# A change to a kernel

A Trainium2 kernel in Tile. Each change is traced through the code before it is run; then its result is given, and at the end why.

## The inputs

From the reference program:

~~~python
D_MODEL = 1024
BATCH = 1
SEQ = 2048
DEPTH = 1
CTX_LEN = 256
GRID_W = 64
CHUNK = 128
ROWS_PER_CHUNK = CHUNK // GRID_W
GM_HEADS = 8
GM_HEAD_DIM = 128
GM_WIDTH = GM_HEADS * GM_HEAD_DIM
SSD_HEADS = 16
SSD_HEAD_DIM = 64
SSD_WIDTH = SSD_HEADS * SSD_HEAD_DIM
SSD_STATE = 128
SSD_GROUPS = 2
SSD_HPG = SSD_HEADS // SSD_GROUPS
SSD_CONV = 5
SSD_CHUNK = 128
CONV_CH = SSD_WIDTH + 2 * SSD_GROUPS * SSD_STATE
SSD_IN_WIDTH = SSD_WIDTH + CONV_CH + 2 * SSD_HEADS
MIX_WIDTH = GM_WIDTH + SSD_WIDTH
IN_WIDTH = 2 * GM_WIDTH + SSD_IN_WIDTH
FFN_HIDDEN = -(-8 * D_MODEL // (3 * 256)) * 256
N_MOD = 6
EPS = 1e-6
kernel_name = "hybrid_gmlp_ssd_dit_block"
_first_inputs = setup_inputs
_narrow_inputs = setup_inputs
~~~

The reference program's inputs, by name, type and shape:

~~~text
x: float32 [1, 2048, 1024]
c: float32 [1, 1024]
ctx: float32 [1, 256, 1024]
c_ctx: float32 [1024]
w_ada: float32 [1, 1024, 6144]
b_ada: float32 [1, 6144]
norm1_w: float32 [1, 1024]
w_in: float32 [1, 1024, 4640]
gm_norm_w: float32 [1, 1024]
gm_ws: float32 [1, 8, 128, 128]
gm_bs: float32 [1, 8, 128]
conv_w: float32 [1, 5, 1536]
conv_b: float32 [1, 1536]
ssd_A_log: float32 [1, 2, 16]
ssd_dt_bias: float32 [1, 2, 16]
ssd_D: float32 [1, 16]
ssd_norm_w: float32 [1, 1024]
w_out: float32 [1, 2048, 1024]
norm2_w: float32 [1, 1024]
ffn_w13: float32 [1, 1024, 5632]
ffn_w2: float32 [1, 2816, 1024]
final_norm_w: float32 [1024]
~~~

## The kernel

This version passes the check below. Parts that the changes do not touch are left out, as marked.

~~~python
from contextlib import ExitStack
import concourse.bass as bass
import concourse.tile as tile
from concourse import bass_utils, mybir
from concourse._compat import with_exitstack
F32 = mybir.dt.float32
F32R = mybir.dt.float32r
I32 = mybir.dt.int32
AF = mybir.ActivationFunctionType
ALU = mybir.AluOpType
PSUM = bass.MemoryType.PSUM
P = 128
D = 1024
KT = D // P
SEQ = 2048
CTX = 256
NCH = SEQ // P
NCC = CTX // P
TB = 512
BLK = 1024
NH = 16
HD = 64
STR_P = (1, 2, 6, 5, 7, 3, 4)
AQ = {p: i for i, p in enumerate(STR_P)}
WQ = {6: 0, 5: 1, 7: 2, 3: 3}
NT2 = 18
NW4 = 5
NHL = 9
NTMA = 14
NREC = 2
NX = 8
PRE = 3
NWP = 6
SIDE = 2.74
ADA0 = 4
NSK = 2
MOD1 = (1, 0, 1, 1, 0, 1, 1, 1)
XBC_ORDER = (8, 10, 9, 11, 0, 1, 2, 3, 4, 5, 6, 7)
HID = 2816
NJ = HID // P
EPS = 1e-6
GELU_C = 0.7978845608028654
GELU_A = 0.044715
U_XBC = 0
U_U = U_XBC + 12
U_V = U_U + 8
U_Z = U_V + 8
U_O = U_Z + 8
U_F = U_O + 16
N_UNITS = U_F + 3 * NJ
V_BADA = 0
V_N1 = 48
V_N2 = 56
V_FN = 64
V_SN = 72
V_GN = 80
V_CB = 88
V_CW = 100
V_N = V_CW + 60
C_LE = 0
C_GT = 128
C_GE = 256
C_LT = 384
C_ID = 512
C_N = 640
R_X = 0
R_B = 512
R_C = 640
R_WF = 768
R_WB = 896
R_N = 1024
@with_exitstack
def kernel_body(ctx: ExitStack, tc: tile.TileContext, xT, ctxp, cc, crow, wad1, wad2, vecs, rows,
                             gmb, wall, wdt, gmw, csts, outT, dbg=None):
    nc = tc.nc
    V, S, G, PE, DMA = nc.vector, nc.scalar, nc.gpsimd, nc.tensor, nc.sync
    keep = ctx.enter_context(tc.tile_pool(name="keep", bufs=1))
    pjs = ctx.enter_context(ExitStack())
    wp = pjs.enter_context(tc.tile_pool(name="wp", bufs=NWP))
    ws = pjs.enter_context(tc.tile_pool(name="ws", bufs=2))
    ap_ = pjs.enter_context(tc.tile_pool(name="act", bufs=16))
    xi = pjs.enter_context(tc.tile_pool(name="xin", bufs=NX))
    sp = pjs.enter_context(tc.tile_pool(name="sml", bufs=8))
    psm = ctx.enter_context(tc.tile_pool(name="psm", bufs=4, space=PSUM))
    pss = ctx.enter_context(tc.tile_pool(name="pss", bufs=4, space=PSUM))
    mix = ctx.enter_context(ExitStack())
    cst = mix.enter_context(tc.tile_pool(name="cst", bufs=1))
    tpa = mix.enter_context(tc.tile_pool(name="tmpa", bufs=NTMA))
    def tma():
        return tpa.tile([P, 520], F32, name="tma", tag="tma")
    tmp = tma
    def xin():
        return xi.tile([P, 520], F32, name="xin", tag="xin")
    def sml():
        return sp.tile([P, 64], F32, name="sml", tag="sml")
    def mmp():
        return psm.tile([P, TB], F32, name="mmp", tag="mmp")
    def smp():
        return pss.tile([P, TB], F32, name="smp", tag="smp")
    def actt():
        return ap_.tile([P, 2, TB], F32R, name="actt", tag="actt")
    def bc(ap, n):
        return ap.broadcast_to(list(ap.shape[:-1]) + [n])
    rec = [[tc.dram_tile([4 if i < 4 else 2, P, R_N], F32, name=f"rec{i}{g}") for g in range(2)] for i in range(5)]
    fscr = [tc.dram_tile([1, 4 * 32 * P], F32, name=f"fscr{i}") for i in range(4)]
    hscr = [tc.dram_tile([P, D], F32, name=f"hscr{i}") for i in range(NCH)]
# ... lines 107 to 115 left out
    cc_sb = keep.tile([P, KT, 2], F32, name="cc_sb")
    DMA.dma_start(cc_sb, cc)
    vec = keep.tile([P, V_N], F32, name="vec")
    ident = keep.tile([P, P], F32, name="ident")
    ones = keep.tile([P, P], F32, name="ones")
    V.memset(ones, 1.0)
    eps_t = keep.tile([P, 1], F32, name="eps_t")
    V.memset(eps_t, EPS)
    m_sb = keep.tile([P, 48, 2], F32, name="m_sb")
    a1 = keep.tile([P, KT, 2], F32, name="a1")
    a2 = keep.tile([P, KT], F32, name="a2")
    sc_t = keep.tile([P, KT, 2], F32, name="sc_t")
    S.activation(sc_t, cc_sb, AF.Tanh, scale=0.5)
    V.scalar_tensor_tensor(out=sc_t, in0=sc_t, scalar=1.0, in1=cc_sb, op0=ALU.add, op1=ALU.mult)
    def ada_load(n):
        for _ in range(n):
            w = actt().bitcast(F32).rearrange("p a b -> p (a b)")
            DMA.dma_start(w, wad1[len(ada_w)])
            ada_w.append(w)
    def ada_mm(nb, rs):
        pr = mmp()
        for k in range(KT):
            PE.matmul(pr[0:2, :], lhsT=sc_t[:, k, :], rhs=ada_w[nb * 4 + k // 2][:, (k % 2) * TB:(k % 2 + 1) * TB], start=(k == 0), stop=(k == KT - 1))
        r = tmp()
        V.tensor_scalar(out=r[0:2, :TB], in0=pr[0:2, :], scalar1=0.5, scalar2=None, op0=ALU.mult)
        rs.append(r)
    def ada_fin(rs):
        pt = smp()
        for i in range(16):
            PE.transpose(out=pt[:, 2 * i:2 * i + 2], in_=rs[i // 4][0:2, (i % 4) * P:(i % 4 + 1) * P], identity=ident[0:2, 0:2])
        V.tensor_tensor(out=m_sb[:, 0:16, :], in0=pt[:, :32].rearrange("p (a b) -> p a b", b=2),
                        in1=bc(vec[:, V_BADA:V_BADA + 16].rearrange("p (a o) -> p a o", o=1), 2), op=ALU.add)
    def ada_rest(mk):
        sb = []
        for i in range(2):
            r, t = mk()[:, :TB], mk()[:, :TB]
            DMA.dma_start(r, crow[:, i * TB:(i + 1) * TB].broadcast_to([P, TB]))
            S.activation(t, r, AF.Tanh, scale=0.5)
            V.scalar_tensor_tensor(out=r, in0=t, scalar=1.0, in1=r, op0=ALU.add, op1=ALU.mult)
            sb.append(r)
        mr = keep.tile([P, 32, 2], F32, name="mr")
        for i in range(32):
# ... lines 158 to 163 left out
        V.tensor_tensor(out=m_sb[:, 16:48, 0], in0=mr[:, :, 0], in1=mr[:, :, 1], op=ALU.add)
        V.tensor_tensor(out=m_sb[:, 16:48, 0], in0=m_sb[:, 16:48, 0], in1=vec[:, V_BADA + 16:V_BADA + 48], op=ALU.add)
        V.scalar_tensor_tensor(out=a2, in0=m_sb[:, 32:40, 0], scalar=1.0, in1=vec[:, V_N2:V_N2 + 8], op0=ALU.add, op1=ALU.mult)
# ... lines 167 to 173 left out
    def unit(u):
        assert order[upos[1]] == u
        upos[1] += 1
        while upos[0] < min(len(order), upos[1] + PRE):
            fifo.append(load_unit(order[upos[0]]))
            upos[0] += 1
        return fifo.pop(0)
    def load_unit(u):
        st = ws.tile([P, D], F32, name="ws", tag="ws")
        DMA.dma_start(st, wall[u])
        hi = wp.tile([P, D], F32R, name="whi", tag="whi")
        lo = wp.tile([P, D], F32R, name="wlo", tag="wlo")
        S.copy(hi, st)
        V.tensor_tensor(out=lo, in0=st, in1=hi.bitcast(F32), op=ALU.subtract)
        return hi, lo
    def mm3(ps, terms, late=False):
        n = len(terms)
        if late:
            for i, (lh, ll, rh, rl) in enumerate(terms):
                PE.matmul(ps, lhsT=lh, rhs=rh, start=(i == 0), stop=False)
                PE.matmul(ps, lhsT=ll, rhs=rh, start=False, stop=False)
            for i, (lh, ll, rh, rl) in enumerate(terms):
                PE.matmul(ps, lhsT=lh, rhs=rl, start=False, stop=(i == n - 1))
            return
        for i, (lh, ll, rh, rl) in enumerate(terms):
            PE.matmul(ps, lhsT=lh, rhs=rh, start=(i == 0), stop=False)
            PE.matmul(ps, lhsT=lh, rhs=rl, start=False, stop=False)
            PE.matmul(ps, lhsT=ll, rhs=rh, start=False, stop=(i == n - 1))
    def newton(ms, w):
        y = sml()[:, :w]
        yi = y.bitcast(I32)
        a = sml()[:, :w]
        V.tensor_scalar(out=yi, in0=ms.bitcast(I32), scalar1=1, scalar2=None, op0=ALU.arith_shift_right)
        V.tensor_scalar(out=yi, in0=yi, scalar1=-1, scalar2=0x5F3759DF, op0=ALU.mult, op1=ALU.add)
        for _ in range(3):
            V.tensor_tensor(out=a, in0=y, in1=y, op=ALU.mult)
            V.scalar_tensor_tensor(out=a, in0=a, scalar=-0.5, in1=ms, op0=ALU.mult, op1=ALU.mult)
            V.scalar_tensor_tensor(out=y, in0=a, scalar=1.5, in1=y, op0=ALU.add, op1=ALU.mult)
        return y
    def rstd_of(ps, n, mk):
        rb, t = mk(), mk()
        S.activation(rb[:, :n], ps[:, :n], AF.Ln, scale=1.0 / D, bias=eps_t)
        S.activation(rb[:, :n], rb[:, :n], AF.Exp, scale=-0.5)
        V.scalar_tensor_tensor(out=t[:, :n], in0=rb[:, :n], scalar=-0.5 / D, in1=rb[:, :n], op0=ALU.mult, op1=ALU.mult)
        V.scalar_tensor_tensor(out=t[:, :n], in0=ps[:, :n], scalar=EPS * D, in1=t[:, :n], op0=ALU.add, op1=ALU.mult)
        V.scalar_tensor_tensor(out=rb[:, :n], in0=t[:, :n], scalar=1.5, in1=rb[:, :n], op0=ALU.add, op1=ALU.mult)
        return rb
    def sq_acc(acc, x, mk, eng=V):
        sq = mk()
        S.activation(sq[:, :TB], x, AF.Square)
        if acc is None:
            return sq
        eng.tensor_tensor(out=acc[:, :TB], in0=acc[:, :TB], in1=sq[:, :TB], op=ALU.add)
        return acc
    def rstd_store(acc, dst, mk):
        ps = smp()
        PE.matmul(ps, lhsT=ones, rhs=acc[:, :TB], start=True, stop=True)
        rb = rstd_of(ps, TB, mk)
        DMA.dma_start(dst, rb[0:1, :TB])
    def stats_x(tb, mk):
        acc = None
        for k in range(KT):
            t = mk()
            DMA.dma_start(t[:, :TB], xT[k * P:(k + 1) * P, tb * TB:(tb + 1) * TB])
            acc = sq_acc(acc, t[:, :TB], mk)
            yield
        yield
        rstd_store(acc, rscr[tb], mk)
        yield
    def load_rb(src, mk):
        rb = mk()
        DMA.dma_start(rb[:, :TB], src.broadcast_to([P, TB]))
        return rb
    def modulate(xt, rb, dst, eng, a, sh):
        xt, rb = xt[:, :TB], rb[:, :TB]
        hi, lo = dst[:, 0, :], dst[:, 1, :]
        if eng is V:
            V.scalar_tensor_tensor(out=xt, in0=xt, scalar=a, in1=rb, op0=ALU.mult, op1=ALU.mult)
            S.activation(hi, xt, AF.Identity, bias=sh)
            V.scalar_tensor_tensor(out=lo, in0=xt, scalar=sh, in1=hi.bitcast(F32), op0=ALU.add, op1=ALU.subtract)
        else:
            G.tensor_tensor(out=xt, in0=xt, in1=rb, op=ALU.mult)
            S.activation(hi, xt, AF.Identity, scale=a, bias=sh)
            G.tensor_scalar(out=xt, in0=xt, scalar1=a, scalar2=sh, op0=ALU.mult, op1=ALU.add)
            V.tensor_tensor(out=lo, in0=xt, in1=hi.bitcast(F32), op=ALU.subtract)
    def load_h1(tb, rb):
        hs = []
        for k in range(KT):
            t = xin()
            DMA.dma_start(t[:, :TB], xT[k * P:(k + 1) * P, tb * TB:(tb + 1) * TB])
            h = actt()
            modulate(t, rb, h, (G, V)[MOD1[k]], a1[:, k, 0:1], m_sb[:, k, 0:1])
            hs.append(h)
        return hs
    def sum_sq(xs, n, eng=V):
        acc = None
        for x in xs:
            sq = tma()
            S.activation(sq[:, :n], x, AF.Square)
            if acc is not None:
                eng.tensor_tensor(out=acc[:, :n], in0=acc[:, :n], in1=sq[:, :n], op=ALU.add)
            else:
                acc = sq
        ps = smp()
        PE.matmul(ps[:, :n], lhsT=ones, rhs=acc[:, :n], start=True, stop=True)
        return rstd_of(ps, n, tma)
    NX2 = CTX + 2
    ada_w, ada_r = [], []
    ada_load(ADA0)
    x2s = []
    for k in range(KT):
        t = xin()
        DMA.dma_start(t[:, :TB], xT[k * P:(k + 1) * P, 2 * TB:3 * TB])
        x2s.append(t[:, :TB])
    ada_load(16 - ADA0)
    DMA.dma_start(vec, vecs)
    DMA.dma_start(ident, csts[:, C_ID:C_ID + P])
    xcs = []
    for i in range(KT // 2):
        t = wp.tile([P, D], F32R, name="wlo", tag="wlo").bitcast(F32)
        DMA.dma_start(t[:, :2 * NX2], ctxp[i])
        xcs.append(t[:, :2 * NX2])
    x3t = [wp.tile([P, D], F32R, name="whi", tag="whi").bitcast(F32) for _ in range(4)]
    x3s = [x3t[k // 2][:, (k % 2) * TB:(k % 2 + 1) * TB] for k in range(KT)]
    def first_units():
        fifo.append(load_unit(order[upos[0]]))
        upos[0] += 1
    def load_x3():
        for k in range(KT):
            DMA.dma_start(x3s[k], xT[k * P:(k + 1) * P, 3 * TB:4 * TB])
    def scale(xs, rb, n, eng):
        for x in xs:
            eng.tensor_tensor(out=x, in0=x, in1=rb[:, :n], op=ALU.mult)
    ada_mm(0, ada_r)
    rb2 = sum_sq(x2s, TB)
    scale(x2s, rb2, TB, V)
    ada_mm(1, ada_r)
    ada_mm(2, ada_r)
    first_units()
    load_x3()
    first_units()
    rbc = sum_sq([t[:, i * NX2:(i + 1) * NX2] for t in xcs for i in range(2)], NX2)
    ada_mm(3, ada_r)
    ada_fin(ada_r)
    V.scalar_tensor_tensor(
        out=a1, in0=m_sb[:, 8:16, :], scalar=1.0,
        in1=bc(vec[:, V_N1:V_N1 + 8].rearrange("p (a o) -> p a o", o=1), 2), op0=ALU.add, op1=ALU.mult)
    cw = cst.tile([P, 12, 6], F32, name="cw")
    V.tensor_scalar(out=cw[:, :, 0:5], in0=vec[:, V_CW:V_CW + 60].rearrange("p (a b) -> p a b", b=5),
                    scalar1=0.5, scalar2=None, op0=ALU.mult)
    V.tensor_scalar(out=cw[:, :, 5], in0=vec[:, V_CB:V_CB + 12], scalar1=0.5, scalar2=None, op0=ALU.mult)
    masks = cst.tile([P, C_ID], F32, name="masks")
    DMA.dma_start(masks, csts[:, 0:C_ID])
    row = cst.tile([P, 80], F32, name="row")
    DMA.dma_start(row, rows.broadcast_to([P, 80]))
    wd2 = cst.tile([P, KT + 1, 2, 32], F32R, name="wd2")
    wd2f = wd2.rearrange("p a b c -> p (a b c)")
    wd = tma()[:, :(KT + 1) * 32]
    G.memset(wd[:, KT * 32:], 0.0)
    DMA.dma_start(wd[:, :KT * 32], wdt)
    wd = wd.rearrange("p (a c) -> p a c", c=32)
    S.copy(wd2[:, :, 0, :], wd)
    V.tensor_tensor(out=wd2[:, :, 1, :], in0=wd, in1=wd2[:, :, 0, :].bitcast(F32), op=ALU.subtract)
    sel = cst.tile([64, 32], F32, name="sel")
    V.tensor_tensor(out=sel, in0=ident[0:64, 0:32], in1=ident[0:64, 32:64], op=ALU.add)
    negA = cst.tile([P, 32], F32, name="negA")
    S.activation(negA, row[:, 32:64], AF.Exp)
    V.tensor_scalar(out=negA, in0=negA, scalar1=-1.0, scalar2=None, op0=ALU.mult)
    NT = NCH + NCC
    dt_sb = cst.tile([P, NT, 32], F32, name="dt_sb")
    acs = cst.tile([P, NT, 32], F32, name="acs")
    nacs = cst.tile([P, NT, 16], F32, name="nacs")
    eac = cst.tile([P, NT, 32], F32, name="eac")
    ddt = cst.tile([P, NT, 32], F32, name="ddt")
    tot = cst.tile([P, NT, 32], F32, name="tot")
    halo = cst.tile([P, 12, 2], F32, name="halo")
    def dt_block(c0, stat):
        nch = sum(n for n, _ in stat) // P
        dfs = []
        for n, xs in stat:
            pd = mmp()
            for k in range(KT):
                for h in range(2):
                    PE.matmul(pd[:, :n], lhsT=wd2f[:, k * 64:k * 64 + P], rhs=xs[k][h], start=(k == 0 and h == 0), stop=(k == KT - 1 and h == 1))
            df = tmp()
            S.copy(df[0:64, :n], pd[0:64, :n])
            dfs.append((df, n))
        yield
        ps = smp()
        i = 0
        for df, n in dfs:
            for c in range(n // P):
                PE.matmul(ps[:, i * 32:(i + 1) * 32], lhsT=df[0:64, c * P:(c + 1) * P], rhs=sel, start=True, stop=True)
                i += 1
        w = nch * 32
        r = tma()
        e = tma()
        v3 = lambda t: t[:, :w].rearrange("p (a b) -> p a b", b=32)
        V.tensor_tensor(out=v3(r), in0=v3(ps), in1=row[:, 0:32].rearrange("p (o b) -> p o b", o=1).broadcast_to([P, nch, 32]), op=ALU.add)
        S.activation(e[:, :w], r[:, :w], AF.Abs)
        S.activation(e[:, :w], e[:, :w], AF.Exp, scale=-1.0)
        S.activation(e[:, :w], e[:, :w], AF.Ln, bias=1.0)
        dt = dt_sb[:, c0:c0 + nch, :]
        V.scalar_tensor_tensor(out=dt, in0=v3(r), scalar=0.0, in1=v3(e), op0=ALU.max, op1=ALU.add)
        a = r
        V.tensor_tensor(out=v3(a), in0=dt, in1=negA.rearrange("p (o b) -> p o b", o=1).broadcast_to([P, nch, 32]), op=ALU.mult)
        f, b = slice(0, 16), slice(16, 32)
        pi, px, pt = smp(), smp(), smp()
        for pp, mf, mb in ((pi, C_LE, C_GE), (px, C_GT, C_LT)):
            PE.matmul(v3(pp)[:, :, f], lhsT=masks[:, mf:mf + P], rhs=v3(a)[:, :, f], start=True, stop=True)
            PE.matmul(v3(pp)[:, :, b], lhsT=masks[:, mb:mb + P], rhs=v3(a)[:, :, b], start=True, stop=True)
        PE.matmul(pt[:, :w], lhsT=ones, rhs=a[:, :w], start=True, stop=True)
        cs = slice(c0, c0 + nch)
        V.tensor_copy(acs[:, cs, :], v3(pi))
        V.tensor_scalar(out=nacs[:, cs, :], in0=acs[:, cs, 16:32], scalar1=-1.0, scalar2=None, op0=ALU.mult)
        for q in range(2):
            pq = smp()
            c4 = c0 + q * 4
            PE.transpose(out=pq[:, :P], in_=acs[:, c4:c4 + 4, :].rearrange("p a b -> p (a b)"), identity=ident)
            t = tma()
            S.copy(t[:, :P], pq[:, :P])
            DMA.dma_start(fscr[c4 // 4].rearrange("o (r x) -> (o r) x", x=P), t[:, :P])
        S.activation(eac[:, cs, :], v3(pi), AF.Exp)
        S.activation(ddt[:, cs, :], v3(px), AF.Exp)
        V.tensor_tensor(out=ddt[:, cs, :], in0=ddt[:, cs, :], in1=dt, op=ALU.mult)
        S.activation(tot[:, cs, :], v3(pt), AF.Exp)
    def conv(raw, ch, n):
        acc = tma()
        S.activation(acc[:, :n], raw[:, 0:n], AF.Identity, scale=cw[:, ch, 0:1], bias=cw[:, ch, 5:6])
        for j in range(1, 5):
            V.scalar_tensor_tensor(out=acc[:, :n], in0=raw[:, j:j + n], scalar=cw[:, ch, j:j + 1], in1=acc[:, :n],
                                   op0=ALU.mult, op1=ALU.add)
        th = tma()
        S.activation(th[:, :n], acc[:, :n], AF.Tanh)
        V.scalar_tensor_tensor(out=acc[:, :n], in0=th[:, :n], scalar=1.0, in1=acc[:, :n], op0=ALU.add, op1=ALU.mult)
        return acc
    def to_tok(o, n, q, ch):
        g, coff = (ch // 4, R_X + (ch % 4) * P) if ch < 8 else (ch - 8, R_B)
        nt = n // P
        ps = smp()
        for c in range(nt):
            PE.transpose(out=ps[:, c * P:(c + 1) * P], in_=o[:, c * P:(c + 1) * P], identity=ident)
        t = tma()
        S.copy(t[:, :n], ps[:, :n])
        DMA.dma_start(rec[q][g][:, :, coff:coff + P].rearrange("c p x -> p c x"),
                      t[:, :n].rearrange("p (c x) -> p c x", x=P))
    def xbc(blk, hs, hc, tail):
        tb0 = blk * 2
        bt = {}
        def convs(ch, raws, rc):
            return (conv(rc, ch, 256) if rc is not None else None), [conv(raws[j], ch, TB) for j in range(2)]
        def finish(ch, oc, os):
            if oc is not None:
                to_tok(oc, 256, 4, ch)
                yield
            for j in range(2):
                o = os[j]
                q = tb0 + j
                if ch < 10:
                    to_tok(o, TB, q, ch)
                if ch in (8, 9):
                    bt[j] = o
                if ch >= 10:
                    g = ch - 10
                    DMA.dma_start(rec[q][g][:, :, R_C:R_C + P].rearrange("c p x -> p c x"),
                                  o[:, :TB].rearrange("p (c x) -> p c x", x=P))
                    ps = smp()
                    for c in range(4):
                        cs = slice(c * P, (c + 1) * P)
                        PE.matmul(ps[:, cs], lhsT=bt[j][:, cs], rhs=o[:, cs], start=True, stop=True)
                    for roff, m in ((R_WF, C_LE), (R_WB, C_GE)):
                        t = tma()
                        V.tensor_tensor(out=t[:, :TB].rearrange("p (c x) -> p c x", x=P), in0=ps.rearrange("p (c x) -> p c x", x=P),
                                        in1=masks[:, m:m + P].rearrange("p (o x) -> p o x", o=1).broadcast_to([P, 4, P]), op=ALU.mult)
                        DMA.dma_start(rec[q][g][:, :, roff:roff + P].rearrange("c p x -> p c x"),
                                      t[:, :TB].rearrange("p (c x) -> p c x", x=P))
                yield
        def mm_ctx(ch, u, raws, rc):
            hi, lo = u
            psc = mmp()
            cs = slice(256, 258) if ch >= 10 else slice(0, 258)
            mm3(psc[:, cs], [(hi[:, k * P:(k + 1) * P], lo[:, k * P:(k + 1) * P], hc[k][:, 0, cs], hc[k][:, 1, cs]) for k in range(KT)])
            S.copy(raws[0][:, 0:2], psc[:, 256:258])
            if ch < 10:
                S.copy(rc[:, 2:258], psc[:, 0:256])
                G.memset(rc[:, 0:2], 0.0)
                G.memset(rc[:, 258:260], 0.0)
        def mm_x(ch, u, raws, j, late=False):
            hi, lo = u
            ps = mmp()
            mm3(ps, [(hi[:, k * P:(k + 1) * P], lo[:, k * P:(k + 1) * P], hs[j][k][:, 0, :], hs[j][k][:, 1, :]) for k in range(KT)], late)
            S.copy(raws[j][:, 2:514], ps)
            if j == 0:
                G.tensor_copy(raws[1][:, 0:2], raws[0][:, 512:514])
                if blk == 1:
                    G.tensor_copy(halo[:, ch, :], raws[0][:, 2:4])
            else:
                G.tensor_copy(raws[0][:, 514:516], raws[1][:, 2:4])
                if blk == 1:
                    G.memset(raws[1][:, 514:516], 0.0)
                else:
                    G.tensor_copy(raws[1][:, 514:516], halo[:, ch, :])
        def bufs(ch):
            return [xin() for _ in range(2)], (tmp() if hc is not None and ch < 10 else None)
        pre = {}
        if hc is not None:
            for ch in XBC_ORDER[:NSK]:
                pre[ch] = (unit(U_XBC + ch),) + bufs(ch)
# ... lines 482 to 485 left out
        for ch in XBC_ORDER:
            if s1 is not None:
                s3, s2 = s2, (s1[0],) + convs(*s1)
            if ch in pre:
# ... lines 490 to 492 left out
            else:
                u = unit(U_XBC + ch)
                raws, rc = bufs(ch)
                if hc is not None:
                    mm_ctx(ch, u, raws, rc)
                else:
                    G.memset(raws[0][:, 0:2], 0.0)
                for j in range(2):
                    mm_x(ch, u, raws, j)
                    yield
                    if j == 0 and s3 is not None:
                        yield from finish(*s3)
                        s3 = None
            if s3 is not None:
                yield from finish(*s3)
                s3 = None
# ... lines 509 to 514 left out
    def gelu2(ps, mk):
        s = mk()
        S.activation(s[:, :TB], ps, AF.Square, scale=GELU_A ** 0.5)
        V.scalar_tensor_tensor(out=s[:, :TB], in0=s[:, :TB], scalar=1.0, in1=ps, op0=ALU.add, op1=ALU.mult)
        S.activation(s[:, :TB], s[:, :TB], AF.Tanh, scale=GELU_C)
        V.scalar_tensor_tensor(out=s[:, :TB], in0=s[:, :TB], scalar=1.0, in1=ps, op0=ALU.add, op1=ALU.mult)
        return s
    def stat_terms(hs, c, us, off):
        j, cc_ = divmod(c, 4)
        cs = slice(cc_ * P, (cc_ + 1) * P)
        r = []
        for k in range(KT):
            hi, lo = us[k // 2]
            fs = slice((k % 2) * TB, (k % 2 + 1) * TB)
            r.append((hs[j][k][:, 0, cs], hs[j][k][:, 1, cs], hi[:, fs], lo[:, fs]))
        return r
    def proj_u(blk, hs):
        for h0 in range(0, 8, 2):
            us = [unit(U_U + h0), unit(U_U + h0 + 1)]
            for j in range(2):
                ts_ = slice((blk * 2 + j) * TB, (blk * 2 + j + 1) * TB)
                for i, (hi, lo) in enumerate(us):
                    m = tmp()
                    DMA.dma_start(m[:, :TB], mscr[h0 + i][:, ts_])
                    ps = mmp()
                    mm3(ps, [(hi[:, k * P:(k + 1) * P], lo[:, k * P:(k + 1) * P], hs[j][k][:, 0, :], hs[j][k][:, 1, :]) for k in range(KT)])
                    t = gelu2(ps, tmp)
                    V.tensor_tensor(out=t[:, :TB], in0=t[:, :TB], in1=m[:, :TB], op=ALU.mult)
                    DMA.dma_start(gmscr[h0 + i][:, ts_], t[:, :TB])
                    yield
    def proj_v(blk, hs):
        def mixing(hh, j, vh):
            ts_ = slice((blk * 2 + j) * TB, (blk * 2 + j + 1) * TB)
            for h in range(4):
                hd = hh * 4 + h
                gw = sp.tile([P, 2, P], F32, name="gw", tag="gw", bufs=2)
                DMA.dma_start(gw[:, 0, :], gmw[:, hd * P:(hd + 1) * P])
                DMA.dma_start(gw[:, 1, :], gmb[:, hd * P:(hd + 1) * P].broadcast_to([P, P]))
                ps = smp()
                for c in range(4):
                    PE.matmul(ps[:, c * P:(c + 1) * P], lhsT=vh[c][:, h * P:(h + 1) * P], rhs=gw[:, 0, :], start=True, stop=True)
                m = tmp()
                V.scalar_tensor_tensor(out=m[:, :TB].rearrange("p (c x) -> p c x", x=P), in0=ps.rearrange("p (c x) -> p c x", x=P),
                                       scalar=vec[:, V_GN + hd:V_GN + hd + 1], in1=gw[:, 1:2, :].broadcast_to([P, 4, P]),
                                       op0=ALU.mult, op1=ALU.add)
                DMA.dma_start(mscr[hd][:, ts_], m[:, :TB])
        prev = None
        for hh in range(2):
            us = [unit(U_V + hh * 4 + i) for i in range(4)]
            for j in range(2):
                vh = []
                for c in range(4):
# ... lines 567 to 575 left out
                    V.tensor_tensor(out=v[:, :TB].rearrange("p (a b) -> p a b", b=P), in0=v[:, :TB].rearrange("p (a b) -> p a b", b=P),
                                    in1=bc(r.rearrange("p (a o) -> p a o", o=1), P), op=ALU.mult)
                    vh.append(v)
                    if c == 1 and prev is not None:
                        mixing(*prev)
                    yield
# ... lines 582 to 584 left out
    def proj_z(blk, hs):
        for g in range(2):
            us = [unit(U_Z + g * 4 + i) for i in range(4)]
            for c in range(8):
                ps = mmp()
                mm3(ps, stat_terms(hs, c, us, 0))
                t = tmp()
                S.activation(t[:, :TB], ps, AF.Tanh, scale=0.5)
                V.scalar_tensor_tensor(out=t[:, :TB], in0=t[:, :TB], scalar=1.0, in1=ps, op0=ALU.add, op1=ALU.mult)
                DMA.dma_start(zscr[blk * 8 + c][:, g * TB:(g + 1) * TB], t[:, :TB])
                yield
    def state_in(rc, g, ci, d):
        xd = tma()
        o = d * 16 + g * 8
        V.tensor_tensor(out=xd[:, :TB].rearrange("p (a b) -> p a b", b=HD),
                        in0=rc[:, R_X:R_X + TB].rearrange("p (a b) -> p a b", b=HD),
                        in1=bc(ddt[:, ci, o:o + 8].rearrange("p (a o) -> p a o", o=1), HD), op=ALU.mult)
        ps = smp()
        PE.matmul(ps, lhsT=rc[:, R_B:R_B + P], rhs=xd[:, :TB], start=True, stop=True)
        return ps
    def state_step(pool, rc, g, ci, d, h):
        ps = state_in(rc, g, ci, d)
        if h is None:
            hn = pool.tile([P, TB], F32, name=f"h{d}{g}", tag=f"h{d}{g}")
            V.tensor_copy(hn, ps)
            return hn
        o = d * 16 + g * 8
        t = tma()
        V.tensor_tensor(out=t[:, :TB].rearrange("p (a b) -> p a b", b=HD), in0=h.rearrange("p (a b) -> p a b", b=HD),
                        in1=bc(tot[:, ci, o:o + 8].rearrange("p (a o) -> p a o", o=1), HD), op=ALU.mult)
        V.tensor_tensor(out=h, in0=t[:, :TB], in1=ps, op=ALU.add)
        return h
    hst = {}
    def load_rec(pool, ci, g, full):
        rc = pool.tile([P, R_N], F32, name="rec_sb", tag="rec_sb")
        w = R_N if full else R_C
        DMA.dma_start(rc[:, :w], rec[ci // 4][g][ci % 4][:, :w])
        return rc
    def ssd_ctx(rp, hp):
        for g in range(2):
            c0, c1 = load_rec(rp, 16, g, False), load_rec(rp, 17, g, False)
            for d, order in ((0, ((16, c0), (17, c1))), (1, ((17, c1), (16, c0)))):
                h = None
                for ci, rc in order:
                    h = state_step(hp, rc, g, ci, d, h)
                hst[(d, g)] = h
                yield
    def ssd_bwd(rp, hp, chunks):
        for c in chunks:
            for g in range(2):
                DMA.dma_start(hscr[c][:, g * TB:(g + 1) * TB], hst[(1, g)])
                if c > 0:
                    rc = load_rec(rp, c, g, False)
                    hst[(1, g)] = state_step(hp, rc, g, c, 1, hst[(1, g)])
                yield
    h3 = lambda t: t.rearrange("p (a b) -> p a b", b=HD)
    hv = lambda ap: bc(ap.rearrange("p (a o) -> p a o", o=1), HD)
    def y_load(rp, c, g):
        return {"rc": load_rec(rp, c, g, True)}
    def y_seg(st, c, g):
        rc = st["rc"]
        Gt = []
        for q in range(2):
            h0 = g * 8 + q * 4
            fb, bb = tma()[:, :TB], tma()[:, :TB]
            o = ((c % 4) * 32 + h0) * P
            DMA.dma_start(fb, fscr[c // 4][:, o:o + TB].broadcast_to([P, TB]))
            DMA.dma_start(bb, fscr[c // 4][:, o + 16 * P:o + 16 * P + TB].broadcast_to([P, TB]))
            A = tma()[:, :TB]
            for e in range(4):
                es = slice(e * P, (e + 1) * P)
                h = h0 + e
                S.activation(bb[:, es], bb[:, es], AF.Identity, bias=nacs[:, c, h:h + 1])
                V.scalar_tensor_tensor(out=fb[:, es], in0=fb[:, es], scalar=acs[:, c, h:h + 1], in1=bb[:, es], op0=ALU.subtract, op1=ALU.min)
                S.activation(A[:, es], rc[:, R_WF:R_WF + P], AF.Copy, scale=dt_sb[:, c, h:h + 1])
                V.scalar_tensor_tensor(out=A[:, es], in0=rc[:, R_WB:R_WB + P], scalar=dt_sb[:, c, 16 + h:17 + h], in1=A[:, es], op0=ALU.mult, op1=ALU.add)
            S.activation(fb, fb, AF.Exp)
            G.tensor_tensor(out=A, in0=A, in1=fb, op=ALU.mult)
            Gt.append(A)
            yield
        st["G"] = Gt
        if c < NCH - 1:
            xd = tma()[:, :TB]
            G.tensor_tensor(out=h3(xd), in0=h3(rc[:, R_X:R_X + TB]), in1=hv(ddt[:, c, g * 8:g * 8 + 8]), op=ALU.mult)
            st["xd"] = xd
        hb = tma()[:, :TB]
        DMA.dma_start(hb, hscr[c][:, g * TB:(g + 1) * TB])
        st["hb"] = hb
        yield
    def y_out(st, c, g, ms):
        rc, Gt, hb = st["rc"], st["G"], st["hb"]
        h = hst[(0, g)]
        py, pf, pb = smp(), smp(), smp()
        PE.matmul(pf, lhsT=rc[:, R_C:R_C + P], rhs=h, start=True, stop=True)
        PE.matmul(pb, lhsT=rc[:, R_C:R_C + P], rhs=hb, start=True, stop=True)
        for e in range(8):
            PE.matmul(py[:, e * HD:(e + 1) * HD], lhsT=Gt[e // 4][:, (e % 4) * P:(e % 4 + 1) * P],
                      rhs=rc[:, R_X + e * HD:R_X + (e + 1) * HD], start=True, stop=True)
        ya, yb = tma()[:, :TB], hb
        V.tensor_tensor(out=h3(ya), in0=h3(pf), in1=hv(eac[:, c, g * 8:g * 8 + 8]), op=ALU.mult)
        V.tensor_tensor(out=h3(yb), in0=h3(pb), in1=hv(eac[:, c, 16 + g * 8:16 + g * 8 + 8]), op=ALU.mult)
        yield
        if c < NCH - 1:
# ... lines 688 to 691 left out
        V.tensor_tensor(out=ya, in0=ya, in1=yb, op=ALU.add)
        V.tensor_tensor(out=ya, in0=ya, in1=py, op=ALU.add)
        G.tensor_tensor(out=h3(yb), in0=h3(rc[:, R_X:R_X + TB]), in1=hv(row[:, 64 + g * 8:64 + g * 8 + 8]), op=ALU.mult)
        V.tensor_tensor(out=ya, in0=ya, in1=yb, op=ALU.add)
        yield
        zt = tma()[:, :TB]
        DMA.dma_start(zt, zscr[c][:, g * TB:(g + 1) * TB])
        V.tensor_tensor(out=ya, in0=ya, in1=zt, op=ALU.mult)
        S.activation(zt, ya, AF.Square, accum_out=ms[:, g:g + 1])
        yield
        return ya
    def y_norm(ys, ms):
        V.tensor_scalar(out=ms, in0=ms, scalar1=1.0 / TB, scalar2=4 * EPS, op0=ALU.mult, op1=ALU.add)
        r = newton(ms, 2)
        for g in range(2):
            S.activation(ys[g], ys[g], AF.Copy, scale=r[:, g:g + 1])
        yield
    def y_store(ys, c):
        for g in range(2):
            ps = smp()
            for i in range(4):
                PE.transpose(out=ps[:, i * P:(i + 1) * P], in_=ys[g][:, i * P:(i + 1) * P], identity=ident)
            t = tma()[:, :TB]
            S.copy(t, ps)
            DMA.dma_start(sscr[c // 4][g * TB:(g + 1) * TB, (c % 4) * P:(c % 4 + 1) * P].rearrange("(i p) t -> p i t", p=P),
                          t.rearrange("p (i t) -> p i t", t=P))
            yield
    def ssd_y(rp):
        its = [(c, g) for c in range(NCH) for g in range(2)]
        st = {}
        st[0] = y_load(rp, *its[0])
        yield from y_seg(st[0], *its[0])
        st[1] = y_load(rp, *its[1])
        ys, ms, norm, store = [], None, None, None
        for i, (c, g) in enumerate(its):
            if i + 1 < len(its):
                yield from y_seg(st[i + 1], *its[i + 1])
            if norm is not None:
                yield from y_norm(*norm[:2])
                norm, store = None, (norm[0], norm[2])
            if g == 0:
                ys, ms = [], sml()[:, :2]
            y = yield from y_out(st.pop(i), c, g, ms)
            ys.append(y)
            if i + 2 < len(its):
                st[i + 2] = y_load(rp, *its[i + 2])
            if store is not None and g == 0:
                yield from y_store(*store)
                store = None
            if g == 1:
                norm = (ys, ms, c)
        yield from y_norm(*norm[:2])
        yield from y_store(norm[0], norm[2])
    def load_mix(tb, half):
        hj = []
        for k in range(KT):
            t = xin()
            if half == 0:
                DMA.dma_start(t[:, :TB], gmscr[k][:, tb * TB:(tb + 1) * TB])
                sn = 0.5
            else:
                DMA.dma_start(t[:, :TB], sscr[tb][k * P:(k + 1) * P, :])
                sn = vec[:, V_SN + k:V_SN + k + 1]
            a = actt()
            S.activation(a[:, 0, :], t[:, :TB], AF.Copy, scale=sn)
            V.scalar_tensor_tensor(out=a[:, 1, :], in0=t[:, :TB], scalar=sn, in1=a[:, 0, :].bitcast(F32), op0=ALU.mult, op1=ALU.subtract)
            hj.append(a)
        return hj
    def out_half(blk, half, hs):
        acc = [None, None]
        pend = None
        for m0 in range(0, 8, 2):
            us = [unit(U_O + half * 8 + m0), unit(U_O + half * 8 + m0 + 1)]
            for j in range(2):
                ts_ = slice((blk * 2 + j) * TB, (blk * 2 + j + 1) * TB)
                for i, (hi, lo) in enumerate(us):
                    m = m0 + i
                    ps = mmp()
# ... lines 770 to 773 left out
                    DMA.dma_start(x2scr[m][:, ts_], t[:, :TB])
                    if pend is not None:
                        rstd_store(*pend)
                        pend = None
# ... lines 778 to 785 left out
    def early(gen, total, lead, fn, box):
        for i in range(total):
            if i == total - lead:
                box.extend(fn())
            if next(gen, 0) is StopIteration:
                break
            yield
        yield from gen
    def run(*gens):
# ... lines 795 to 797 left out
        while len(done) < len(live):
            for i, l in enumerate(live):
                if i in done:
                    continue
                l[2] += l[1] if main[0] is not None else 1
                while l[2] >= 1:
                    l[2] -= 1
# ... lines 805 to 809 left out
    def chain(*gens):
        for g in gens:
            yield from g
    cctx = ExitStack()
    cp = cctx.enter_context(tc.tile_pool(name="ctxp", bufs=1))
    hcp = [cp.tile([P, 2, 2, NX2], F32R, name=f"hc{k}") for k in range(KT // 2)]
    hc = [hcp[k // 2][:, k % 2, :, :] for k in range(KT)]
    hs = [[], []]
    def put(x, dst, n, a, sh):
        S.activation(dst[:, 0, n], x, AF.Identity, scale=a, bias=sh)
        G.tensor_scalar(out=x, in0=x, scalar1=a, scalar2=sh, op0=ALU.mult, op1=ALU.add)
        V.tensor_tensor(out=dst[:, 1, n], in0=x, in1=dst[:, 0, n].bitcast(F32), op=ALU.subtract)
    for k in range(KT):
        h = actt()
        put(x2s[k], h, slice(0, TB), a1[:, k, 0:1], m_sb[:, k, 0:1])
        hs[0].append(h)
    for i, t in enumerate(xcs):
        ks = slice(2 * i, 2 * i + 2)
        t3 = t.rearrange("p (a b) -> p a b", a=2)
        for k in range(2):
            V.scalar_tensor_tensor(out=t3[:, k, 0:CTX], in0=t3[:, k, 0:CTX], scalar=a1[:, 2 * i + k, 1:2], in1=rbc[:, 0:CTX], op0=ALU.mult, op1=ALU.mult)
            V.tensor_scalar(out=t3[:, k, 0:CTX], in0=t3[:, k, 0:CTX], scalar1=m_sb[:, 2 * i + k, 1:2], scalar2=None, op0=ALU.add)
        V.tensor_tensor(out=t3[:, :, CTX:NX2], in0=t3[:, :, CTX:NX2],
                        in1=rbc[:, CTX:NX2].rearrange("p (o b) -> p o b", o=1).broadcast_to([P, 2, 2]), op=ALU.mult)
        V.tensor_tensor(out=t3[:, :, CTX:NX2], in0=t3[:, :, CTX:NX2], in1=bc(a1[:, ks, 0:1], 2), op=ALU.mult)
        V.tensor_tensor(out=t3[:, :, CTX:NX2], in0=t3[:, :, CTX:NX2], in1=bc(m_sb[:, ks, 0:1], 2), op=ALU.add)
        S.copy(hcp[i][:, :, 0, :], t3)
        V.tensor_tensor(out=hcp[i][:, :, 1, :], in0=t3, in1=hcp[i][:, :, 0, :].bitcast(F32), op=ALU.subtract)
    rb3 = sum_sq(x3s, TB, G)
    for k in range(KT):
        h = actt()
        V.tensor_tensor(out=x3s[k], in0=x3s[k], in1=rb3[:, :TB], op=ALU.mult)
        put(x3s[k], h, slice(0, TB), a1[:, k, 0:1], m_sb[:, k, 0:1])
        hs[1].append(h)
    def stat(hs_):
        return [(TB, [(h[:, 0, :], h[:, 1, :]) for h in hj]) for hj in hs_]
# ... lines 846 to 848 left out
    rp = mix.enter_context(tc.tile_pool(name="recp", bufs=NREC))
    hp = mix.enter_context(tc.tile_pool(name="hp", bufs=1))
    LEAD = 8
    h0 = []
    run((chain(proj_v(1, hs), proj_u(1, hs), early(proj_z(1, hs), 16, LEAD, lambda: [load_h1(j, load_rb(rscr[j], tmp)) for j in range(2)], h0)), 1),
        (chain(ssd_ctx(rp, hp), ssd_bwd(rp, hp, range(15, 7, -1)), stats_x(0, tma), stats_x(1, tma), ada_rest(tma)), 1.4))
    hs = h0
    for _ in xbc(0, hs, None, dt_block(0, stat(hs))):
        pass
# ... lines 858 to 867 left out
    hlp = ctx.enter_context(tc.tile_pool(name="hlp", bufs=1, reuse_waits="tile"))
    t2p = ctx.enter_context(tc.tile_pool(name="t2p", bufs=NT2, reuse_waits="tile"))
    w4p = ctx.enter_context(tc.tile_pool(name="w4p", bufs=NW4, reuse_waits="tile"))
    hlw = ctx.enter_context(tc.tile_pool(name="hlw", bufs=NHL, reuse_waits="tile"))
    def t2():
        return t2p.tile([P, TB], F32, name="t2", tag="t2")
    def w4():
        return w4p.tile([P, D], F32, name="w4", tag="w4")
    def hl4():
        return hlw.tile([P, D], F32R, name="hl4", tag="hl4")
    def split(x, hi, lo, eng=V):
        S.copy(hi, x)
        eng.tensor_tensor(out=lo, in0=x, in1=hi.bitcast(F32), op=ALU.subtract)
    def sub(o, a, b, eng):
        eng.tensor_tensor(out=o, in0=a, in1=b, op=ALU.subtract)
    def add(o, a, b, eng):
        eng.tensor_tensor(out=o, in0=a, in1=b, op=ALU.add)
    A0, A1 = slice(0, TB), slice(TB, D)
    def prep_hl(blk):
        hl = {(p, k): hlp.tile([P, 2, TB], F32R, name=f"hl{p}_{k}", tag=f"hl{p}_{k}") for p in STR_P for k in range(4)}
        rb = []
        for j in range(2):
            r = t2()
            DMA.dma_start(r, r2scr[blk * 2 + j].broadcast_to([P, TB]))
            rb.append(r)
        def gen():
            for k in range(4):
                h = {}
                for q in (0, 1):
                    for j in range(2):
# ... lines 898 to 900 left out
                        V.scalar_tensor_tensor(out=x, in0=x, scalar=a2[:, kk:kk + 1], in1=rb[j], op0=ALU.mult, op1=ALU.mult)
                        S.activation(x, x, AF.Identity, bias=m_sb[:, 24 + kk, 0:1])
                        h[q, j] = x
                def put2(p, x, eng=V):
                    t = hl[p, k]
                    split(x, t[:, 0, :], t[:, 1, :], eng)
                put2(1, h[0, 0])
                put2(2, h[1, 0])
# ... lines 909 to 921 left out
    def f1_load(jj):
        u, g = w4(), w4()
        DMA.dma_start(u, wall[U_F + 3 * jj + 1])
        DMA.dma_start(g, wall[U_F + 3 * jj])
        return u, g
# ... lines 927 to 944 left out
    def f1_mm(ps, w, hl, p, first):
        hi, lo = w[p]
        for k in range(4):
            ms_ = slice(k * P, (k + 1) * P)
            t = hl[p, k]
            PE.matmul(ps, lhsT=hi[:, ms_], rhs=t[:, 0, :], start=first and k == 0, stop=False, skip_group_check=not first)
            PE.matmul(ps, lhsT=hi[:, ms_], rhs=t[:, 1, :], start=False, stop=False, skip_group_check=not first)
            PE.matmul(ps, lhsT=lo[:, ms_], rhs=t[:, 0, :], start=False, stop=k == 3, skip_group_check=not first)
    def w2_sums(i):
        a, b = w4(), w4()
        DMA.dma_start(a, wall[U_F + 3 * (2 * i) + 2])
        DMA.dma_start(b, wall[U_F + 3 * (2 * i + 1) + 2])
        s1, s2, s4 = t2(), t2(), t2()
        add(s1, a[:, A1], b[:, A1], G)
        sub(s2, s1, a[:, A0], G)
        sub(s4, b[:, A0], s2, G)
        sub(a[:, A1], a[:, A0], a[:, A1], G)
        for q, s in ((5, s1), (6, s2), (3, s4), (7, a[:, A1])):
            DMA.dma_start(wscr[i][WQ[q]], s)
# ... lines 964 to 968 left out
        def stage_x(t):
            s = st[t] = {"A": mmp(), "B": smp()}
            f1_mm(s["A"], ws_[t], hl, 1, True)
            s["s1"] = t2()
            S.copy(s["s1"], s["A"])
            f1_mm(s["B"], ws_[t], hl, 2, True)
            add(s["s1"], s["B"], s["s1"], V)
        def stage_y(t):
            s = st[t]
            s["C"] = smp()
            f1_mm(s["A"], ws_[t], hl, 6, False)
            s["u2"] = t2()
            S.copy(s["u2"], s["A"])
            f1_mm(s["C"], ws_[t], hl, 5, True)
            s["c22"] = t2()
            S.copy(s["c22"], s["C"])
            f1_mm(s["A"], ws_[t], hl, 7, False)
            add(s["c22"], s["A"], s["c22"], V)
            S.activation(s["c22"], s["c22"], AF.Silu)
# ... lines 988 to 1019 left out
    def ffn2(blk, side):
        NK = NJ // 2
# ... lines 1022 to 1025 left out
        def load(n):
            p, i = steps[n]
            w = raw[n] = w4()
            DMA.dma_start(w[:, A0], ascr[blk][i][AQ[p]])
            if p in WQ:
                src_ = wscr[i][WQ[p]]
            else:
                hh, c = {1: (2 * i, A0), 2: (2 * i + 1, A0), 4: (2 * i + 1, A1)}[p]
                src_ = wall[U_F + 3 * hh + 2][:, c]
            DMA.dma_start(w[:, A1], src_)
        def prep(n):
            w = raw.pop(n)
            hi, lo = hl4(), hl4()
            split(w, hi, lo)
            rdy[n] = (hi, lo)
        def upd(p, m):
            j, mo = {1: (0, 0), 2: (0, 0), 6: (1, 0), 3: (1, 0), 5: (1, 4), 7: (1, 4), 4: (0, 4)}[p]
            if (j, mo + m) not in x2:
                x = x2[j, mo + m] = t2()
                DMA.dma_start(x, x2scr[mo + m][:, (blk * 2 + j) * TB:(blk * 2 + j + 1) * TB])
            x = x2[j, mo + m]
            V.scalar_tensor_tensor(out=x, in0=bank[p][m], scalar=m_sb[:, 40 + mo + m, 0:1], in1=x, op0=ALU.mult, op1=ALU.add)
        acc = [None, None]
        LD, PP = 4, 2
# ... lines 1050 to 1080 left out
    def final(blk, j, x2, acc):
        ts_ = slice((blk * 2 + j) * TB, (blk * 2 + j + 1) * TB)
        ps = smp()
        PE.matmul(ps, lhsT=ones, rhs=acc[:, :TB], start=True, stop=True)
        rb = rstd_of(ps, TB, t2)
        for k in range(KT):
            x = x2[j, k]
            V.scalar_tensor_tensor(out=x, in0=x, scalar=vec[:, V_FN + k:V_FN + k + 1], in1=rb[:, :TB], op0=ALU.mult, op1=ALU.mult)
            DMA.dma_start(outT[k * P:(k + 1) * P, ts_], x)
    def slow(g, skip, every):
        for _ in range(skip):
            yield
        for _ in g:
            for _ in range(every):
                yield
# ... lines 1096 to 1106 left out
    def col(a):
        return np.ascontiguousarray(a.reshape(-1, P).T)
    def stat_units(w):
        k, n = w.shape
        return w.reshape(KT, P, n // P, P).transpose(2, 1, 0, 3).reshape(n // P, P, KT * P)
    def move_units(w):
        return w.reshape(4, 2, P, 2, TB).transpose(3, 0, 2, 1, 4).reshape(8, P, 2 * TB)
# ... lines 1114 to 1130 left out
    cs = np.zeros((P, C_N), np.float32)
# ... lines 1132 to 1147 left out
def kernel(**inputs):
# ... lines 1149 to 1154 left out
    for name, a in lay.items():
        arrays[f"in_{name}_dram"] = a
        args.append(nc.dram_tensor(f"in_{name}_dram", a.shape, mybir.dt.from_np(a.dtype), kind="ExternalInput").ap())
    args.append(nc.dram_tensor("out_0_dram", (D, SEQ), F32, kind="ExternalOutput").ap())
# ... lines 1159 to 1163 left out
~~~

## The check

Each version is built for the chip and then run in the instruction-level simulator with its race detector on. The run must end, and the outputs must be finite and agree with the reference within bounds. A version can fail by a data race, a semaphore race, a deadlock, NaN or inf, wrong values, a read of memory that it has not written, or a refusal by the build. The simulator fills memory that was never written with NaN and refuses most reads of bytes that still belong to an earlier tile. Tile gives a tile its slot at its first write; tiles of one tag take their slots in the order in which the code first writes them, while other ready work may be reordered; a deadlock over slots is found when the kernel is built.

## Change 1, to the kernel above

~~~diff
--- before.py
+++ after.py
@@ -39,6 +39,8 @@
 HID = 2816
 NJ = HID // P
 EPS = 1e-6
+TINY = 1e-37
+BIG = 1e30
 GELU_C = 0.7978845608028654
 GELU_A = 0.044715
 U_XBC = 0
@@ -66,9 +68,8 @@
 R_X = 0
 R_B = 512
 R_C = 640
-R_WF = 768
-R_WB = 896
-R_N = 1024
+R_CB = 768
+R_N = 896
 @with_exitstack
 def kernel_body(ctx: ExitStack, tc: tile.TileContext, xT, ctxp, cc, crow, wad1, wad2, vecs, rows,
                              gmb, wall, wdt, gmw, csts, outT, dbg=None):
@@ -324,6 +325,9 @@
     V.tensor_scalar(out=cw[:, :, 5], in0=vec[:, V_CB:V_CB + 12], scalar1=0.5, scalar2=None, op0=ALU.mult)
     masks = cst.tile([P, C_ID], F32, name="masks")
     DMA.dma_start(masks, csts[:, 0:C_ID])
+    cut = cst.tile([P, 2, P], F32, name="cut")
+    for i, m in enumerate((C_LE, C_GE)):
+        V.tensor_scalar(out=cut[:, i, :], in0=masks[:, m:m + P], scalar1=BIG, scalar2=-BIG, op0=ALU.mult, op1=ALU.add)
     row = cst.tile([P, 80], F32, name="row")
     DMA.dma_start(row, rows.broadcast_to([P, 80]))
     wd2 = cst.tile([P, KT + 1, 2, 32], F32R, name="wd2")
@@ -342,7 +346,7 @@
     NT = NCH + NCC
     dt_sb = cst.tile([P, NT, 32], F32, name="dt_sb")
     acs = cst.tile([P, NT, 32], F32, name="acs")
-    nacs = cst.tile([P, NT, 16], F32, name="nacs")
+    nacs = cst.tile([P, NT, 32], F32, name="nacs")
     eac = cst.tile([P, NT, 32], F32, name="eac")
     ddt = cst.tile([P, NT, 32], F32, name="ddt")
     tot = cst.tile([P, NT, 32], F32, name="tot")
@@ -385,7 +389,9 @@
         PE.matmul(pt[:, :w], lhsT=ones, rhs=a[:, :w], start=True, stop=True)
         cs = slice(c0, c0 + nch)
         V.tensor_copy(acs[:, cs, :], v3(pi))
-        V.tensor_scalar(out=nacs[:, cs, :], in0=acs[:, cs, 16:32], scalar1=-1.0, scalar2=None, op0=ALU.mult)
+        V.tensor_scalar(out=v3(e), in0=dt, scalar1=TINY, scalar2=None, op0=ALU.max)
+        S.activation(e[:, :w], e[:, :w], AF.Ln)
+        V.tensor_tensor(out=nacs[:, cs, :], in0=v3(e), in1=acs[:, cs, :], op=ALU.subtract)
         for q in range(2):
             pq = smp()
             c4 = c0 + q * 4
@@ -441,12 +447,10 @@
                     for c in range(4):
                         cs = slice(c * P, (c + 1) * P)
                         PE.matmul(ps[:, cs], lhsT=bt[j][:, cs], rhs=o[:, cs], start=True, stop=True)
-                    for roff, m in ((R_WF, C_LE), (R_WB, C_GE)):
-                        t = tma()
-                        V.tensor_tensor(out=t[:, :TB].rearrange("p (c x) -> p c x", x=P), in0=ps.rearrange("p (c x) -> p c x", x=P),
-                                        in1=masks[:, m:m + P].rearrange("p (o x) -> p o x", o=1).broadcast_to([P, 4, P]), op=ALU.mult)
-                        DMA.dma_start(rec[q][g][:, :, roff:roff + P].rearrange("c p x -> p c x"),
-                                      t[:, :TB].rearrange("p (c x) -> p c x", x=P))
+                    t = tma()
+                    S.copy(t[:, :TB], ps)
+                    DMA.dma_start(rec[q][g][:, :, R_CB:R_CB + P].rearrange("c p x -> p c x"),
+                                  t[:, :TB].rearrange("p (c x) -> p c x", x=P))
                 yield
         def mm_ctx(ch, u, raws, rc):
             hi, lo = u
@@ -650,17 +654,16 @@
             o = ((c % 4) * 32 + h0) * P
             DMA.dma_start(fb, fscr[c // 4][:, o:o + TB].broadcast_to([P, TB]))
             DMA.dma_start(bb, fscr[c // 4][:, o + 16 * P:o + 16 * P + TB].broadcast_to([P, TB]))
-            A = tma()[:, :TB]
-            for e in range(4):
-                es = slice(e * P, (e + 1) * P)
-                h = h0 + e
-                S.activation(bb[:, es], bb[:, es], AF.Identity, bias=nacs[:, c, h:h + 1])
-                V.scalar_tensor_tensor(out=fb[:, es], in0=fb[:, es], scalar=acs[:, c, h:h + 1], in1=bb[:, es], op0=ALU.subtract, op1=ALU.min)
-                S.activation(A[:, es], rc[:, R_WF:R_WF + P], AF.Copy, scale=dt_sb[:, c, h:h + 1])
-                V.scalar_tensor_tensor(out=A[:, es], in0=rc[:, R_WB:R_WB + P], scalar=dt_sb[:, c, 16 + h:17 + h], in1=A[:, es], op0=ALU.mult, op1=ALU.add)
-            S.activation(fb, fb, AF.Exp)
-            G.tensor_tensor(out=A, in0=A, in1=fb, op=ALU.mult)
-            Gt.append(A)
+            for x, o, eng in ((fb, 0, G), (bb, 16, V)):
+                x3 = x.rearrange("p (e t) -> p e t", t=P)
+                eng.tensor_tensor(out=x3, in0=x3, in1=cut[:, o // 16:o // 16 + 1, :].broadcast_to([P, 4, P]), op=ALU.add)
+                for e in range(4):
+                    es = slice(e * P, (e + 1) * P)
+                    S.activation(x[:, es], x[:, es], AF.Exp, bias=nacs[:, c, o + h0 + e:o + h0 + e + 1])
+            V.tensor_tensor(out=fb, in0=fb, in1=bb, op=ALU.add)
+            f3 = fb.rearrange("p (e t) -> p e t", t=P)
+            V.tensor_tensor(out=f3, in0=f3, in1=rc[:, R_CB:R_CB + P].rearrange("p (o t) -> p o t", o=1).broadcast_to([P, 4, P]), op=ALU.mult)
+            Gt.append(fb)
             yield
         st["G"] = Gt
         if c < NCH - 1:
@@ -735,7 +738,7 @@
             ys.append(y)
             if i + 2 < len(its):
                 st[i + 2] = y_load(rp, *its[i + 2])
-            if store is not None and g == 0:
+            if store is not None and g == 1:
                 yield from y_store(*store)
                 store = None
             if g == 1:
~~~

### Trace

1. The hunks, in diff order.
   - Constants: `TINY = 1e-37`, `BIG = 1e30`.
   - Record layout: `R_WF`/`R_WB` go, `R_CB = 768` comes, `R_N` falls from 1024 to 896.
   - `cut`, [P,2,128] F32 in `cst`, is made from `masks`.
   - `nacs` grows from 16 to 32 columns per chunk.
   - `dt_block`: `e` (tag `tma`) is reused for ln dt, and `nacs` = ln dt − acs.
   - `xbc.finish`: one unmasked copy of `ps` goes to `R_CB` instead of two masked ones.
   - `y_seg`: tile `A` disappears. `fb` and `bb` get the cut and a biased Exp, are summed, and are multiplied by the record's `R_CB` block. `fb` becomes the entry of `Gt`.
   - `ssd_y`: `y_store` runs after `y_out` with `g == 1` instead of `g == 0`.

2. Record layout. Does every column that is read have a writer? `to_tok` writes columns 0..511 for ch 0..7 and 512..639 for ch 8, 9. Ch 10, 11 write `R_C` at 640..767 and `R_CB` at 768..895. `load_rec` with full set reads `:896`, all of it written for q 0..3. The context loads use `w = R_C`, columns 0..639. The removed names have no printed user left. This closes.

3. `cut`. `masks` is loaded by the DMA just above, and Tile orders the DMA before the read. Mask 1 gives 1e30 − 1e30 = 0 exactly, since both immediates are the same fp32 value. Mask 0 gives −1e30. The operands are fp32 in SBUF on VectorE, which is legal. Index 0 is C_LE and index 1 is C_GE.

4. Space. Does `cst` still fit? In bytes per partition:
   - `wp` 12·4096 = 49152, `ws` 8192, `act` 16·4096 = 65536, `xin` 8·2080 = 16640.
   - `sml` with `gw` 2048 + 2048 = 4096, `tmpa` 14·2080 = 29120, printed `keep` tiles with `mr` 2560. The sum so far is 175296.
   - `cst` before: 288+2048+320+2304+128+128+2304+2304+1152+6912+96 = 17984. After: +1152 +1024 = 20160.
   - First phase with `ctxp` (4·4128 = 16512): 175296+20160+16512 = 211968.
   - Second phase with `recp` (2·3584 = 7168) and `hp` (8192): 210816.

   The Trainium skill's SBUF page gives 224 − 16 ≈ 208 KiB usable, about 212,800 bytes. The margin is about 850 bytes. The FFN phase of the passing kernel already sums to 2560 + 28·4096 + 18·2048 + 5·4096 + 9·4096 = 211456, so the old peak was only 512 bytes below the new one. It fits on the printed tiles. The nine lines 107 to 115 are left out, so a small doubt stays.

5. `dt_block`. Is `e` free to be overwritten? Its last reader is the `scalar_tensor_tensor` that writes `dt`, earlier on VectorE, and Tile tracks the WAR. `V.tensor_scalar(out=v3(e), in0=dt, scalar1=TINY ...)` writes all w columns, then Ln reads w columns. 1e-37 is a normal fp32, so ln is at least about −85.2, with no −inf. `acs[:, cs, :]` is written by the copy just before. For nch = 8 and c0 = 0, `nacs[:, 0:8, :]` and `v3(e)` are both [P,8,32]. No later `tma()` stands between `e` and this last use, so the longer life blocks no slot.

6. `finish`. `ps` is fully written by four 128-column matmuls. ScalarE reads it once into an fp32 SBUF tile, which is legal for PSUM. One tile and one DMA replace two, so slot pressure falls.

7. `y_seg` indices. For g = 0, q = 0, h0 = 0: `fb` gets fscr rows h0..h0+3 and `bb` rows 16+h0... Could the loop's `o` spoil the DMA offsets? Both DMAs precede the loop, and `o` is recomputed for the next q. The bias columns are `o + h0 + e`: 0..3 and 16..19. For g = 1, q = 1 they are 12..15 and 28..31, the last within 32. `cut` is indexed 0 and 1.

8. `y_seg` values. Old: weight s≤t times dt_f times exp(acs_f[t] − acs_f[s]), plus the mirrored backward term, where `min` chose the decaying side. New: exp(acs[t] + ln dt[s] − acs[s] + cut). On the kept side the exponent is at most ln dt. On the cut side it is about −1e30, and the ScalarE page states Exp of −Inf is 0 and far negatives are near 0. Both terms survive on the diagonal, dt_f + dt_b, as before. Dt below 1e-37 contributes nothing visible. The added rounding is about one ulp of acs. Values agree.

9. `y_seg` legality. The GpSimd add is SBUF only, with matching [P,4,128] shapes. It works partition by partition, so the Q7 cores do not cross. VectorE multiplies `f3` by `rc` broadcast over e. `fb` is then stationary for `py`, as `A` was. `bb` ends with the add.

10. `ssd_y` store. Is a store lost or doubled? At c = 0, g = 1, `store` is None and `norm` is set. At c = 1, g = 0, norm runs and store = chunk 0; at g = 1 it is written and cleared, and then `norm` is replaced. At c = 15, chunk 14 is stored at g = 1 and chunk 15 after the loop. All 16 are stored once.

11. Slots of tag `tma` (14). Does the later store overfill them? At the end of `y_seg` for i+1:
    - With g = 0: item i holds G0, G1, xd, hb = 4, item i+1 holds 4, `ys` of the previous chunk 2. Total 10, old and new.
    - With g = 1: 4 + 4 + `ya` of g = 0, so 9 before. Now the previous `ys` add 2, giving 11.
    - Inside the new q = 1 step: 4 + 2 + 1 + (G0, fb, bb) = 10. In `y_out` the Gt tiles are last read before `ya` is first written, leaving 4+2+1+xd+hb+ya = 10.

    So `ssd_y` alone fits with 3 left. Its partner in `run` is in left-out lines. `proj_u` takes `m` and `s`, reaching 13. `proj_v` may hold seven, which 10 would not have allowed if the peaks met. `out_half` has its tile lines partly left out; with two live accumulators and two scratch tiles it would reach 15, but that is not shown.

12. Readers of `sscr`. The store moves later, so would a `load_mix(.., 1)` come before it in code order? The schedule is in left-out lines. If the loads follow the whole of `ssd_y`, nothing changes. PSUM use at the moved store is one `smp` tile after the `y_out` tiles are read, as before.

13. `ms` and `newton` keep their lifetimes, since `y_store` reads neither. Record tiles: st[i+1] and st[i+2] with `NREC = 2`, and item i's last read lies in `y_out`; this is unchanged.

14. Weighing. No certain fault appears. The doubts are a slot deadlock from 11 held tiles in step 11 and the narrow margin in step 4. The riskiest new access is the biased Exp over a masked −1e30, closed by the finite cut and the clamp `scalar1=TINY`. The forecast is a pass, with deadlock as the chief alternative.

Verdict before the run: it passes the check (chance of passing: 72 in 100).

### Result

The version passed the check.

## Why change 1 passed

A near version produced NaN or inf:

~~~text
NonfiniteError: dt.float32@tma_6830_set:[[520, 128], [1, 128]]_acted has 3775 nonfinite elements, 23.040771484375%
~~~

From that version to this one (the hunks that bear on the fault; 2 others are left out):

~~~diff
--- before.py
+++ after.py
@@ -41,5 +41,5 @@
 EPS = 1e-6
 TINY = 1e-37
-HUGE = 3e38
+BIG = 1e30
 GELU_C = 0.7978845608028654
 GELU_A = 0.044715
@@ -327,4 +326,7 @@
     masks = cst.tile([P, C_ID], F32, name="masks")
     DMA.dma_start(masks, csts[:, 0:C_ID])
+    cut = cst.tile([P, 2, P], F32, name="cut")
+    for i, m in enumerate((C_LE, C_GE)):
+        V.tensor_scalar(out=cut[:, i, :], in0=masks[:, m:m + P], scalar1=BIG, scalar2=-BIG, op0=ALU.mult, op1=ALU.add)
     row = cst.tile([P, 80], F32, name="row")
     DMA.dma_start(row, rows.broadcast_to([P, 80]))
@@ -655,17 +655,13 @@
             DMA.dma_start(fb, fscr[c // 4][:, o:o + TB].broadcast_to([P, TB]))
             DMA.dma_start(bb, fscr[c // 4][:, o + 16 * P:o + 16 * P + TB].broadcast_to([P, TB]))
-            for e in range(4):
-                es = slice(e * P, (e + 1) * P)
-                h = h0 + e
-                S.activation(fb[:, es], fb[:, es], AF.Exp, bias=nacs[:, c, h:h + 1])
-            for e in range(4):
-                es = slice(e * P, (e + 1) * P)
-                h = h0 + e + 16
-                S.activation(bb[:, es], bb[:, es], AF.Exp, bias=nacs[:, c, h:h + 1])
-            for x, r in ((fb, R_WF), (bb, R_WB)):
+            for x, o, eng in ((fb, 0, G), (bb, 16, V)):
                 x3 = x.rearrange("p (e t) -> p e t", t=P)
-                V.scalar_tensor_tensor(out=x3, in0=x3, scalar=HUGE, in1=rc[:, r:r + P].rearrange("p (o t) -> p o t", o=1).broadcast_to([P, 4, P]),
-                                       op0=ALU.min, op1=ALU.mult)
+                eng.tensor_tensor(out=x3, in0=x3, in1=cut[:, o // 16:o // 16 + 1, :].broadcast_to([P, 4, P]), op=ALU.add)
+                for e in range(4):
+                    es = slice(e * P, (e + 1) * P)
+                    S.activation(x[:, es], x[:, es], AF.Exp, bias=nacs[:, c, o + h0 + e:o + h0 + e + 1])
             V.tensor_tensor(out=fb, in0=fb, in1=bb, op=ALU.add)
+            f3 = fb.rearrange("p (e t) -> p e t", t=P)
+            V.tensor_tensor(out=f3, in0=f3, in1=rc[:, R_CB:R_CB + P].rearrange("p (o t) -> p o t", o=1).broadcast_to([P, 4, P]), op=ALU.mult)
             Gt.append(fb)
             yield
~~~

The fragile place is the Exp in `y_seg`. On the masked side of the diagonal, acs[t] − acs[s] has the growing sign. The old code avoided this with `op1=ALU.min` across the two directions, which the change removes. Now `eng.tensor_tensor(... in1=cut[...] ..., op=ALU.add)` runs before `S.activation(x[:, es], x[:, es], AF.Exp, bias=nacs[...])`. The cut is 0 on kept entries and −1e30 elsewhere. A masked exponent is therefore hugely negative but finite, and Exp gives about 0. On kept entries the exponent is at most ln dt, and `TINY` keeps that logarithm finite.

The near version took Exp of the unmasked sum and only then applied `scalar=HUGE` with `op0=ALU.min` and the 0/1-masked record block. The message reports a 128-column slice of a `tma` tile with 3775 nonfinite elements, which is 23.04% of 128·128 = 16384. That shape fits one `es` slice of `fb` or `bb`, likely the Exp output; the message does not say which. The later `min` could not help, because the check tests the tile as Exp leaves it.

The deciding rule comes from the message: a nonfinite result of an activation fails, even where a later line would clamp and zero it. What the near version would give on a chip was not run.

The trace in hindsight. The forecast was right. Step 8 decided it: it put the cut-side exponent at "about −1e30" and the kept side at "at most ln dt", which is why Exp stays finite. It did not spell out that the bare difference overflows. The sums of step 4 recount to 211968 and 210816 against about 212,800, and step 11's peak of 11 held `tma` tiles also recounts. The pass settles both open doubts, the narrow margin of step 4 and a slot deadlock from the later `y_store`. Step 11's figures for the partner generators and step 12's order of `sscr` reads rested on left-out lines.

To carry over. When a masked decay is rewritten as exp of a sum, check the sign of the exponent on the masked side and, where it grows, that the mask or a bound such as the old `min` is applied before Exp. In this check, a clamp or zero multiply after Exp comes too late.
